# A change to a kernel

A Trainium2 kernel in raw Bass. Each change is traced through the code before it is run; then its result is given, and at the end why.

## The inputs

From the reference program:

~~~python
D_MODEL = 2048
BATCH = 1
SEQ = 256
DEPTH = 2
HEAD_DIM = 128
N_HEADS = 8
N_KV_HEADS = 2
IDX_HEADS = 16
IDX_DIM = 64
MAX_TOPK = 256
Q_BLOCK = 128
CONV_CH = 512
CONV_WIDTH = 31
MEM_LEN = 256
MEM_HEADS = 4
FFN_DIM = 4 * D_MODEL
ROPE_THETA = 500000.0
ROT_FRACTION = 4
N_BRANCH = 3
EPS = 1e-6
ATTN_DIM = N_HEADS * HEAD_DIM
KV_DIM = N_KV_HEADS * HEAD_DIM
MEM_DIM = MEM_HEADS * HEAD_DIM
SPLITS = (ATTN_DIM, KV_DIM, KV_DIM, IDX_HEADS * IDX_DIM, IDX_DIM, IDX_HEADS,
          2 * CONV_CH, MEM_DIM, N_BRANCH * D_MODEL)
N_IN = sum(SPLITS)
kernel_name = "hybrid_dsa_conformer_memory_gated_block"
_drawn_inputs = setup_inputs
def setup_inputs(seed: int = 0) -> dict:
    key = jax.random.key(seed)
    ks = jax.random.split(key, 32)
    def nrm(k, shape, fan_in, extra=1.0):
        return jax.random.normal(k, shape, jnp.float32) * (fan_in ** -0.5) * extra
    def gain(k, shape):
        return 1.0 + 0.1 * jax.random.normal(k, shape, jnp.float32)
    def bias(k, shape):
        return 0.02 * jax.random.normal(k, shape, jnp.float32)
    res_scale = (2 * DEPTH) ** -0.5
    x = jax.random.normal(ks[0], (BATCH, SEQ, D_MODEL), jnp.float32)
    mem = jax.random.normal(ks[1], (BATCH, MEM_LEN, D_MODEL), jnp.float32)
    offsets = jax.random.randint(ks[2], (BATCH, 1), 0, 1024, dtype=jnp.int32)
    positions = offsets + jnp.arange(SEQ, dtype=jnp.int32)[None, :]
    return {
        "x": x,
        "mem": mem,
        "positions": positions,
        "norm1_g": gain(ks[3], (DEPTH, D_MODEL)),
        "w_in": nrm(ks[4], (DEPTH, D_MODEL, N_IN), D_MODEL),
        "q_norm_g": gain(ks[5], (DEPTH, HEAD_DIM)),
        "k_norm_g": gain(ks[6], (DEPTH, HEAD_DIM)),
        "mem_norm_g": gain(ks[7], (DEPTH, D_MODEL)),
        "w_mem_kv": nrm(ks[8], (DEPTH, D_MODEL, 2 * MEM_DIM), D_MODEL),
        "mq_norm_g": gain(ks[9], (DEPTH, HEAD_DIM)),
        "mk_norm_g": gain(ks[10], (DEPTH, HEAD_DIM)),
        "conv_in_b": bias(ks[11], (DEPTH, 2 * CONV_CH)),
        "conv_w": nrm(ks[12], (DEPTH, CONV_WIDTH, CONV_CH), CONV_WIDTH),
        "conv_b": bias(ks[13], (DEPTH, CONV_CH)),
        "conv_ln_g": gain(ks[14], (DEPTH, CONV_CH)),
        "conv_ln_b": bias(ks[15], (DEPTH, CONV_CH)),
        "gate_b": bias(ks[16], (DEPTH, N_BRANCH * D_MODEL)),
        "w_attn_o": nrm(ks[17], (DEPTH, ATTN_DIM, D_MODEL), ATTN_DIM),
        "w_mem_o": nrm(ks[18], (DEPTH, MEM_DIM, D_MODEL), MEM_DIM),
        "w_conv_o": nrm(ks[19], (DEPTH, CONV_CH, D_MODEL), CONV_CH),
        "conv_o_b": bias(ks[20], (DEPTH, D_MODEL)),
        "w_out": nrm(ks[21], (DEPTH, D_MODEL, D_MODEL), D_MODEL, res_scale),
        "norm2_g": gain(ks[22], (DEPTH, D_MODEL)),
        "w_up": nrm(ks[23], (DEPTH, D_MODEL, FFN_DIM), D_MODEL),
        "w_down": nrm(ks[24], (DEPTH, FFN_DIM, D_MODEL), FFN_DIM, res_scale),
    }
def setup_inputs(seed=0):
    import zlib
    import numpy as np
    out = dict(_drawn_inputs(seed))
    spreads = {}
    factors = {'q_norm_g': 6.547,
     'k_norm_g': 6.44,
     'mem_norm_g': 8.0,
     'mq_norm_g': 8.0,
     'mk_norm_g': 8.0,
     'conv_in_b': 8.0,
     'conv_b': 5.302,
     'conv_ln_b': 8.0,
     'gate_b': 8.0,
     'conv_o_b': 7.017}
    for name, (base, spread) in spreads.items():
        noise = np.random.default_rng([zlib.crc32(name.encode()), seed]).standard_normal(out[name].shape)
        drawn = base * np.exp(spread * noise) if base else spread * noise
        out[name] = __import__('jax').numpy.asarray(drawn.astype(out[name].dtype))
    for name, factor in factors.items():
        out[name] = (out[name] * factor).astype(out[name].dtype)
    return out
~~~

## The kernel

This version passes the check below. Parts that the changes do not touch are left out, as marked.

~~~python
from contextlib import ExitStack, contextmanager
import numpy as np
import concourse.bass as bass
from concourse import mybir
F32 = mybir.dt.float32
F32R = mybir.dt.float32r
I32 = mybir.dt.int32
ALU = mybir.AluOpType
ACT = mybir.ActivationFunctionType
AX_X = mybir.AxisListType.X
P = 128
LAYERS = 2
SEQ = 256
T = SEQ // P
D = 2048
KT = D // P
HEAD = 128
HEADS, KV_HEADS, MEM_HEADS = 8, 2, 4
IDX_HEADS, IDX_DIM = 16, 64
TOPK = 64
CONV = 512
TAPS = 31
FFN = 4 * D
EPS = 1e-6
COL = 512
CB = D // COL
SCALE = float(HEAD) ** -0.5
# ... lines 28 to 39 left out
UNITS = 8
CHUNKS = 4
(G_IQ0, G_IKW, G_IQ1, G_GLUA, G_GLUG, G_MK, G_MV, G_MQ, G_KV, G_Q0, G_Q1) = range(FRONT)
PAIR = {g: i % 2 for i, g in enumerate((G_IQ1, G_GLUA, G_GLUG, G_MK, G_MV, G_MQ, G_KV, G_Q0, G_Q1))} | {G_IQ0: 1}
GROUPS = FRONT + 4 * CB + CB + 2 * FFN // COL
HALF_A, HALF_I = HEAD // 4 // 2, IDX_DIM // 4 // 2
# ... lines 46 to 50 left out
ROUND = 1.5 * 2.0 ** 23
PI_MAX = 3.1415925
UNSEEN = -(2.0 ** 127)
# ... lines 54 to 61 stand in the diff
INDEX_AT = 36
CONV_IN_FILL = [50, 51]
# ... lines 64 to 74 stand in the diff
    f += [(n, "ikw", t, 0) for t, n in enumerate(IKW_FILL)]
    f += [(n, "norm", CB - 1, t) for t, n in enumerate(NORM_FILL)]
    f += [(n, "k", h, 0) for h, n in enumerate(K_FILL)]
    f += [(MEM_FILL[t][i], "mem", t, i) for t in range(T) for i in range(KT // 4)]
    f += [(IQ_FILL[h][t], "iq", h, t) for h in range(2) for t in range(T)]
    f += [(n, "conv_in", t, 0) for t, n in enumerate(CONV_IN_FILL)]
    f += [(n, "mk", t, 0) for t, n in enumerate(MK_FILL)]
    f += [(n, "mq", t, 0) for t, n in enumerate(MQ_FILL)]
    f += [(Q_FILL[h][t], "q", h, t) for h in range(2) for t in range(T)]
# ... lines 84 to 90 stand in the diff
def fills_until(name):
# ... lines 92 to 104 stand in the diff
FREQ_A = [float(np.float32(THETA) ** (np.float32(-2.0 * i) / np.float32(2 * HALF_A))) for i in range(HALF_A)]
FREQ_I = [float(np.float32(THETA) ** (np.float32(-2.0 * i) / np.float32(2 * HALF_I))) for i in range(HALF_I)]
# ... lines 107 to 116 stand in the diff
              "hid_relu": 16, "hid_ready": 16},
    "merge": {"group": 4, "unit": 32, "acc0": 3, "acc1": 3, "fill": 2, "tp0": 1, "tp1": 1, "tp_hi": 2,
              "dve_step": 4, "bias_in": 32, "gate_in": 3, "gate_tanh": 3, "bias_used": 1,
# ... lines 120 to 123 left out
class Place:
# ... lines 125 to 130 left out
    def now(self, name):
        return self.base[name] + self.n[name]
    def next(self, name, by=1):
        self.n[name] += by
        self.counted.add(name)
        return self.now(name)
# ... lines 137 to 142 left out
    def emptied(self, name):
        b, k = self.mark[name]
        return b, self.base[f"tp{b}"] + k + 1
# ... lines 146 to 159 left out
def build(nc, x, mem, positions, norm1_g, w_in, q_norm_g, k_norm_g, mem_norm_g, w_mem_kv, mq_norm_g,
# ... lines 161 to 163 left out
    with ctx:
        kb = 1024
        base = (nc.sbuf_base + 31) // 32 * 32
        ctx.enter_context(nc.sbuf_tensor("arena", [P, nc.sbuf_usable_end - base - 64], mybir.dt.uint8))
        def at(name, shape, offset, dt=F32):
            n = 4
            for s in shape[1:]:
                n *= s
            assert base + offset + n <= nc.sbuf_usable_end, name
            return nc.alloc_sbuf_tensor_at(name, shape, dt, offset=base + int(offset))
# ... lines 174 to 176 left out
        hT_hi = at("hT_hi", [P, KT, SEQ], 64 * kb, F32R)
        hT_lo = at("hT_lo", [P, KT, SEQ], 80 * kb, F32R)
        bT_hi = at("bT_hi", [P, KT, SEQ], 96 * kb, F32R)
# ... lines 180 to 185 stand in the diff
        kT = at("kT", [P, KV_HEADS, SEQ], B + 24 * kb)
        s_buf = at("s_buf", [P, 3, T, SEQ], B + 26 * kb)
        X = 128 * kb
        x_tok = at("x_tok", [P, T, D], X)
        iq_tok = at("iq_tok", [P, T, IDX_HEADS, IDX_DIM], X)
        iqT = at("iqT", [P, IDX_HEADS // 2, SEQ], X + 8 * kb)
        mask = at("mask", [P, T, SEQ], X)
# ... lines 193 to 198 stand in the diff
        xg = at("xg", [P, 2, T, COL], W)
        wide = at("wide", [P, D], W)
        gain = at("gain", [P, D], W + 8 * kb)
        mk_tok = at("mk_tok", [P, T, MEM_HEADS, HEAD], W)
# ... lines 203 to 209 stand in the diff
        cT_lo = at("cT_lo", [P, CONV // P, SEQ], S + 26 * kb, F32R)
        oT_hi = at("oT_hi", [P, HEADS, SEQ], S + 30 * kb, F32R)
        oT_lo = at("oT_lo", [P, HEADS, SEQ], S + 38 * kb, F32R)
        moT_hi = at("moT_hi", [P, MEM_HEADS, SEQ], S + 46 * kb, F32R)
# ... lines 214 to 219 left out
        uT = at("uT", [P, CONV // P, TAPS - 1 + SEQ], S + 38 * kb)
        conv_acc = at("conv_acc", [P, CONV // P, SEQ], S + 54 * kb)
        glu_b = at("glu_b", [P, 2, CONV], S + 54 * kb)
        squares = at("squares", [P, T, COL], S + 58 * kb)
        tap_rows = at("tap_rows", [TAPS + 1, CONV], S + 58 * kb)
# ... lines 225 to 230 left out
        tapT = at("tapT", [P, CONV // P, TAPS + 1], S + 63 * kb)
# ... lines 232 to 242 left out
        head_gain = keep("head_gain", [P, 4, HEAD])
# ... lines 244 to 271 left out
        acc = ctx.enter_context(nc.psum_tensor("acc", [P, 2, T, COL], F32))
        tp = ctx.enter_context(nc.psum_tensor("tp", [P, 2, 4, P], F32))
        sc = ctx.enter_context(nc.psum_tensor("sc", [P, 2, T, SEQ], F32))
        x_park = nc.dram_tensor("x_park", (T, P, D), F32, kind="Internal").ap()
        def sem(name):
            return ctx.enter_context(nc.semaphore(name))
# ... lines 278 to 280 left out
        unit_done = sem("unit_done")
        acc_free = [sem(f"acc_free{i}") for i in range(2)]
        tp_full = sem("tp_full")
# ... lines 284 to 287 left out
        dve_step = sem("dve_step")
        act_step = sem("act_step")
        pool_step = sem("pool_step")
# ... lines 291 to 296 stand in the diff
        mem_in = sem("mem_in")
        front_in = sem("front_in")
        ln_in = sem("ln_in")
        bias_in = sem("bias_in")
# ... lines 301 to 306 left out
        scaled = sem("scaled")
# ... lines 308 to 313 left out
        chosen = sem("chosen")
        glu_here = sem("glu_here")
# ... lines 316 to 322 stand in the diff
        ln_scaled = sem("ln_scaled")
        y_tanh_ready = sem("y_tanh_ready")
# ... lines 325 to 339 left out
        NAMES = ["group", "unit", "acc0", "acc1", "fill", "tp0", "tp1", "tp_hi", "score", "sc0", "sc1",
                 "dve_step", "act_step", "pool_step",
# ... lines 342 to 348 stand in the diff
        chunked = {"p": P, "k": 4}
        v_in = w_in.rearrange("l (c k p) n -> l c p k n", **chunked)
# ... lines 351 to 359 left out
        mem_tokens = mem.rearrange("b (t p) d -> (b t) p d", p=P)
        out_tokens = out.rearrange("b (t p) d -> (b t) p d", p=P)
        def rows(row, parts=P):
            return row.partition_broadcast(parts)
# ... lines 364 to 376 left out
        def _(sp):
            here = Place(["unit"])
            def load(c, source):
# ... lines 380 to 385 stand in the diff
                    for c in range(CHUNKS):
                        load(c, view[l, c, :, :, c0:c0 + w])
                with sp.Fori(0, CB) as cb, here.loop("merge", cb, 0, CB):
# ... lines 389 to 405 left out
            sp.wait_ge(x_new, LAYERS * (CB + CB * FFN // D))
            sp.dma_start(out_tokens.rearrange("t p d -> p t d"), x_tok[:, :, :]).then_inc(out_done, 16)
            sp.wait_ge(out_done, 16)
        @block.tensor
        def _(pe):
            here = Place(NAMES)
            pe.sem_inc(unit_done, 4)
            for s in (*acc_free, *tp_free, *sc_free):
                pe.sem_inc(s, 1)
            pe.wait_ge(ready, 1)
            def unit(u, a_hi, a_lo, kts, w, pair, first, last):
                if first:
                    pe.wait_ge(acc_free[pair], here.next(f"acc{pair}"))
                pe.wait_ge(lo_ready, here.next("unit") + 8)
# ... lines 420 to 427 left out
                mm.then_inc(unit_done, 1)
            def fill(name, tiles):
# ... lines 430 to 436 left out
                mm.then_inc(tp_full, 1)
            def emptied(*names):
                for name in names:
                    b, value = here.emptied(name)
                    pe.wait_ge(tp_free[b], value)
            def emptied_before(n):
                for i in range(n):
                    b = (here.bank + i) % 2
                    pe.wait_ge(tp_free[b], here.now(f"tp{b}") + 1)
            def norm_fill(b, t):
                if t == 0:
                    pe.wait_ge(scaled, here.next("scaled"))
# ... lines 449 to 453 left out
            def ikw_unit(u, first, last):
                if first:
                    pe.wait_ge(sc_free[0], here.next("sc0"))
                pe.wait_ge(lo_ready, here.next("unit") + 8)
# ... lines 458 to 464 left out
                mm.then_inc(unit_done, 1)
# ... lines 466 to 471 left out
            def head_output(j):
                emptied(("p", j, 0))
                b = here.fill(("o", j, 0))
                pe.wait_ge(tp_free[b], here.now(f"tp{b}"))
                o = tp[:, b, 0:2, :].rearrange("p a d -> p (a d)")
                for kt in range(T):
                    if j < MEM_HEADS:
# ... lines 479 to 484 stand in the diff
                for _, what, i, j in [f for f in FILLS if f[0] == n]:
                    name = (what, i, j)
                    if what == "taps":
                        pe.wait_ge(front_in, here.next("front_in", 16 * FRONT_DMAS))
                        pe.sem_inc(waited, 1)
# ... lines 490 to 496 left out
                    elif what == "mem":
                        if j == 0:
                            pe.wait_ge(scaled, here.next("scaled"))
# ... lines 500 to 508 left out
                    elif what == "conv_in":
                        if i == 0:
                            pe.wait_ge(glu_done, here.next("glu_done"))
# ... lines 512 to 521 left out
                        if j == 0:
                            pe.wait_ge(rows_ready, here.next("rows_ready"))
                        fill(name, [q_tok[:, j, h] for h in range(4 * i, 4 * i + 4)])
# ... lines 525 to 530 stand in the diff
                            pe.wait_ge(swish_done, here.next("swish_done"))
                        fill(name, [y_tok[:, i, c * P:(c + 1) * P] for c in range(CONV // P)])
                    elif what == "p":
# ... lines 534 to 554 left out
            def merge(first):
                for m in range(4 * UNITS):
# ... lines 557 to 560 left out
                    elif m < 26:
# ... lines 562 to 564 left out
                        unit(m % 8, cT_hi, cT_lo, (2 * u, 2 * u + 1), COL, 0, u == 0, u == 1)
                    elif m < 28:
                        if first and m == 26:
                            emptied(("o", MEM_HEADS - 1, 0))
# ... lines 569 to 577 stand in the diff
                    else:
                        merged_fill(m - 7)
# ... lines 580 to 612 left out
            with pe.Fori(0, LAYERS) as l, here.loop("layer", l, 0, LAYERS):
                for n in range(FRONT * UNITS):
                    g, u = divmod(n, UNITS)
                    if n == 0:
# ... lines 617 to 624 stand in the diff
                    else:
                        unit(u, *a, (2 * u, 2 * u + 1), COL, PAIR[g], u == 0, u == UNITS - 1)
                    side(n)
# ... lines 628 to 642 left out
        def _(act):
            here = Place(NAMES)
            def alone():
                act.sem_inc(waited, 1)
            def split(u, w):
                c = u // 2
                if u % 2 == 0:
                    if u == 0:
                        here.next("group")
                    act.wait_ge(landed[c], here.now("group") * 16)
                act.wait_ge(unit_done, here.next("unit"))
                act.activation(hi[:, u % 4, :, 0:w], raw[:, c, 2 * (u % 2):2 * (u % 2) + 2, 0:w],
                               ACT.Copy).then_inc(hi_ready, 1)
            def take(name, out_ap, n=4, w=P, scale=1.0):
                act.wait_ge(tp_full, here.next("fill"))
                b = here.fill(name)
                act.activation(out_ap, tp[:, b, 0:n, 0:w], ACT.Copy, scale=scale).then_inc(tp_free[b], 1)
            def take_high(name, out_ap, n=4, scale=1.0):
                act.wait_ge(tp_full, here.next("fill"))
                b = here.fill(name)
                act.activation(out_ap, tp[:, b, 0:n, :], ACT.Copy, scale=scale).then_inc(tp_hi, 1)
            def square_sum(source, sums):
                if here.n["squared"] or here.base["squared"].__class__ is not int:
                    act.wait_ge(squared, here.now("squared"))
# ... lines 667 to 677 left out
            def block_done(e):
                act.wait_ge(unit_done, origin[0] + e + 5)
            def side(n):
                for _, what, i, j in [f for f in FILLS if f[0] + EMPTY_AFTER == n]:
# ... lines 682 to 687 left out
                    elif what == "ikw":
                        act.wait_ge(tp_full, here.next("fill"))
# ... lines 690 to 693 left out
                        act.sem_inc(tp_free[b], 1)
# ... lines 695 to 700 left out
                    elif what == "conv_in":
                        if i == 0:
                            act.wait_ge(pad_ready, here.next("pad_ready"))
# ... lines 704 to 712 left out
                    elif what == "conv_out":
                        take(name, y_tok[:, i].rearrange("p (c s) -> p c s", s=P))
# ... lines 715 to 720 stand in the diff
                        take_high(name, o.rearrange("p (t s) -> p t s", t=T), n=2)
                if n == X_SQUARES:
                    x_squares(CB - 1)
                if n == IKW_TAKEN:
# ... lines 725 to 727 left out
                    act.sem_inc(sc_free[0], 1)
                for i, g in enumerate((G_IQ0, G_IQ1)):
                    if n == IQ_TAKEN[i]:
# ... lines 731 to 734 left out
                        for t in range(T):
                            ins = act.activation(iq_tok[:, t, 8 * i:8 * i + 8, :].rearrange("p h d -> p (h d)"),
                                                 acc[:, PAIR[g], t], ACT.Copy, scale=rstd[:, 0, t:t + 1])
                        ins.then_inc(acc_free[PAIR[g]], 1)
                if n in MEM_SQUARES:
                    act.wait_ge(mem_in, here.next("mem_in", 16))
# ... lines 741 to 752 left out
                if n == GLU_TANH:
                    act.wait_ge(glu_here, here.next("glu_here"))
                    act.activation(glu_g[:, :, :], glu_g[:, :, :], ACT.Tanh, scale=0.5).then_inc(glu_tanh, 1)
                if n in ROWS_TAKEN:
# ... lines 757 to 764 left out
                    for t in range(T):
                        act.activation(squares[:, t, 0:heads * HEAD], acc[:, PAIR[g], t, 0:heads * HEAD],
                                       ACT.Square, scale=rstd[:, kind, t:t + 1])
                        ins = act.activation(dest[:, t].rearrange("p h d -> p (h d)"), acc[:, PAIR[g], t],
# ... lines 769 to 774 left out
                if n == MV_TAKEN:
                    block_done(G_MV * UNITS + 7)
                    for t in range(T):
                        ins = act.activation(mv_tok[:, t].rearrange("p h d -> p (h d)"), acc[:, PAIR[G_MV], t],
# ... lines 779 to 793 left out
                if n == Y_TANH:
                    act.wait_ge(ln_scaled, here.next("ln_scaled"))
                    act.activation(y_tanh[:, :, :], y_tok[:, :, :], ACT.Tanh, scale=0.5).then_inc(y_tanh_ready, 1)
            def merged_take(t, cols):
                if t in range(T):
                    act.wait_ge(tp_full, here.next("fill"))
# ... lines 800 to 814 left out
            def x_squares(b):
                act.wait_ge(scaled, here.next("scaled"))
                for t in range(T):
                    square_sum(x_tok[:, t, b * COL:(b + 1) * COL], sq_sum[:, t, b:b + 1])
            def mlp(first, last):
                for m in range(8 * UNITS):
# ... lines 821 to 826 left out
                    if r == 0 and b in range(CB):
# ... lines 828 to 830 left out
                        for t in range(T):
                            ins = act.activation(hidden[:, b % 2, t], acc[:, (1, 0)[b % 2], t], ACT.Relu,
                                                 scale=rstd[:, 2, t:t + 1])
                        ins.then_inc(hid_relu, 1)
                        act.wait_ge(hid_relu, here.next("hid_relu"))
                        act.sem_inc(acc_free[(1, 0)[b % 2]], 1)
                    b, t = divmod(m - 15, UNITS)
                    if b in range(CB) and t in range(T):
                        take_high(("hidden", b, t), bT_hi[:, 4 * b:4 * b + 4, t * P:(t + 1) * P])
                    if last:
# ... lines 841 to 846 stand in the diff
            act.activation(sin[:, :, :], angle[:, :, :], ACT.Sin).then_inc(act_step, 1)
            act.activation(cos[:, :, :], fold[:, :, :], ACT.Sin, scale=-1.0,
# ... lines 849 to 875 left out
        def _(dve):
            here = Place(NAMES)
            origin = [0]
            def step(ins):
                ins.then_inc(dve_step, 1)
                here.next("dve_step")
            def settle(back=0):
                dve.wait_ge(dve_step, here.now("dve_step") - back)
            def link(ins):
                step(ins)
                settle()
            def alone():
                dve.sem_inc(waited, 1)
            def split(u, w):
                dve.wait_ge(hi_ready, here.next("unit"))
                dve.tensor_tensor(lo[:, u % 4, :, 0:w], raw[:, u // 2, 2 * (u % 2):2 * (u % 2) + 2, 0:w],
                                  hi[:, u % 4, :, 0:w].bitcast(F32), ALU.subtract).then_inc(lo_ready, 1)
            def take_low(name, dst, src, n=4, scale=None):
                b = here.fill(name)
                dve.wait_ge(tp_hi, here.next("tp_hi"))
                if scale is None:
                    ins = dve.tensor_tensor(dst, tp[:, b, 0:n, :], src.bitcast(F32), ALU.subtract)
                else:
                    ins = dve.scalar_tensor_tensor(dst, tp[:, b, 0:n, :], scale, src.bitcast(F32), ALU.mult,
                                                   ALU.subtract)
                ins.then_inc(tp_free[b], 1)
            def means(kind, sums):
                dve.wait_ge(squared, here.next("squared", T * CB))
                link(dve.tensor_reduce(mean_sq[:, kind], sums[:, :, :], AX_X, ALU.add))
                dve.tensor_scalar(mean_sq[:, kind], mean_sq[:, kind], 1.0 / D, EPS, ALU.mult,
                                  ALU.add).then_inc(mean_ready, 1)
# ... lines 907 to 910 left out
            def scale_block(b):
                cols = slice(b * COL, (b + 1) * COL)
                dve.tensor_tensor(xg[:, b % 2], x_tok[:, :, cols], over(gain[:, cols], 1, T),
                                  ALU.mult).then_inc(scaled, 1)
            def x_side(m):
                for b, n in enumerate(X_BLOCK_DONE):
                    if m == n:
                        if b == 0:
                            dve.wait_ge(gain_in, here.next("gain_in", 16))
# ... lines 920 to 922 left out
            def block_done(e):
                dve.wait_ge(unit_done, origin[0] + e + 5)
            def conv_taps(n):
                k = n - CONV_AT
                if k not in range(TAPS):
                    return
                if k == 0:
# ... lines 930 to 942 stand in the diff
                    settle()
                    dve.sem_inc(conv_done, 1)
# ... lines 945 to 958 left out
            def head(j):
                r = j % 3
                dve.wait_ge(sc_full, here.next("score"))
                if j >= 3:
                    dve.wait_ge(tp_full, fill_count[("p", j - 3, 0)] + here.base["fill"])
                if j < MEM_HEADS:
                    ins = dve.tensor_scalar(s_buf[:, r], sc[:, j % 2], SCALE, None, ALU.mult)
                else:
                    if j == MEM_HEADS:
                        dve.wait_ge(causal_done, here.next("causal_done"))
                    ins = dve.scalar_tensor_tensor(s_buf[:, r], sc[:, j % 2], SCALE, mask[:, :, :], ALU.mult,
                                                   ALU.add)
                ins.then_inc(sc_free[j % 2], 1)
                here.next(f"sc{j % 2}")
                dve.wait_ge(sc_free[j % 2], here.now(f"sc{j % 2}") + 1)
                dve.tensor_reduce(neg_max[:, r], s_buf[:, r], AX_X, ALU.max, negate=True).then_inc(logits, 1)
            def side(n):
# ... lines 976 to 1003 left out
                if n - INDEX_AT - EMPTY_AFTER in range(IDX_HEADS):
# ... lines 1005 to 1010 left out
                    for t in range(T):
                        w = iw[:, t, s:s + 1]
                        if s == 0:
                            ins = dve.tensor_scalar(index[:, t], relu[:, 0, t], w, None, ALU.mult)
                        else:
                            ins = dve.scalar_tensor_tensor(index[:, t], relu[:, s % 2, t], w, index[:, t],
# ... lines 1017 to 1020 left out
                if n == GLU_A_TAKEN:
# ... lines 1022 to 1024 left out
                    for t in range(T):
                        ins = dve.scalar_tensor_tensor(glu_a[:, t], acc[:, PAIR[G_GLUA], t], rstd[:, 0, t:t + 1],
                                                       glu_b[:, 0], ALU.mult, ALU.add)
                    ins.then_inc(acc_free[PAIR[G_GLUA]], 1)
                if n == GLU_G_TAKEN:
                    block_done(G_GLUG * UNITS + 7)
                    for t in range(T):
                        ins = dve.scalar_tensor_tensor(glu_g[:, t], acc[:, PAIR[G_GLUG], t], rstd[:, 0, t:t + 1],
# ... lines 1033 to 1077 left out
                if n == LN_APPLY:
                    dve.wait_ge(ln_root, here.next("ln_root"))
                    for t in range(T):
                        ins = dve.tensor_scalar(y_tok[:, t], y_tok[:, t], mean_var[:, t, 0:1], ln_rstd[:, t:t + 1],
# ... lines 1082 to 1097 left out
            def merge(first, c):
                for m in range(4 * UNITS):
# ... lines 1100 to 1107 left out
                    if m in GATE_TAKEN:
# ... lines 1109 to 1112 left out
                        for t in range(T):
                            ins = dve.scalar_tensor_tensor(gates[:, i, t], acc[:, (1, 0, 1)[i], t],
# ... lines 1115 to 1133 left out
            def add_block(b, pair, e):
                block_done(e)
                xb = x_tok[:, :, b * COL:(b + 1) * COL]
                dve.tensor_tensor(xb, acc[:, pair], xb, ALU.add).then_inc(x_new, 1)
                dve.wait_ge(x_new, here.next("x_new"))
                dve.sem_inc(acc_free[pair], 1)
            def mlp(first, last):
                for m in range(8 * UNITS):
# ... lines 1142 to 1151 left out
                    if r == 0 and b in range(CB):
                        dve.wait_ge(hid_relu, here.next("hid_relu"))
                        dve.tensor_tensor(hidden[:, b % 2], hidden[:, b % 2], hidden[:, b % 2],
                                          ALU.mult).then_inc(hid_ready, 1)
# ... lines 1156 to 1166 left out
            dve.sem_inc(lo_ready, 8)
# ... lines 1168 to 1174 left out
            link(dve.tensor_scalar(turns[:, :, :], turns[:, :, :], ROUND, None, ALU.subtract))
            for part in (PI_1, PI_2, PI_3):
                link(dve.scalar_tensor_tensor(angle[:, :, :], turns[:, :, :], -part, angle[:, :, :],
                                              ALU.mult, ALU.add))
# ... lines 1179 to 1186 stand in the diff
                scale_block(b)
                if b >= 1:
                    for t in range(T):
# ... lines 1190 to 1224 left out
        def _(pool):
            here = Place(NAMES)
            def link(ins):
                ins.then_inc(pool_step, 1)
                pool.wait_ge(pool_step, here.next("pool_step"))
                alone()
            def alone():
                pool.sem_inc(waited, 1)
            def rotate(rows_, half, f0):
# ... lines 1234 to 1242 left out
                link(pool.tensor_tensor(a, a, bs, ALU.subtract))
                return pool.tensor_tensor(b, b, as_, ALU.add)
            def root(kind):
                pool.wait_ge(mean_ready, here.next("mean_ready"))
# ... lines 1247 to 1252 stand in the diff
                    pool.wait_ge(ik_here, here.next("ik_here", T))
                    alone()
                    link(pool.tensor_scalar(iw[:, :, :], ikw_tok[:, :, IDX_DIM:IKW], IDX_SCALE, None, ALU.mult))
                    link(rotate(ikw_tok[:, :, 0:IDX_DIM].unsqueeze(2), HALF_I, HALF_A))
                    pool.tensor_copy(ik_twice[:, :, :, :], over(ikw_tok[:, :, 0:IDX_DIM], 2, 2)
                                     ).then_inc(ik_turned, 1)
                if n == MEM_FILL[0][-1] + 1:
                    pool.wait_ge(tp_full, here.now("fill") + fills_until(("mem", 0, KT // 4 - 1)))
                    alone()
                    pool.dma_start(wide[:, :], mem_tokens[1]).then_inc(mem_in, 16)
                if n in IQ_TAKEN:
                    i = IQ_TAKEN.index(n)
                    pair = PAIR[(G_IQ0, G_IQ1)[i]]
                    pool.wait_ge(acc_free[pair], here.now(f"acc{pair}") + 2)
                    alone()
                    rotate(iq_tok[:, :, 8 * i:8 * i + 8], HALF_I, HALF_A).then_inc(iq_turned, 1)
                if n - 1 in ROWS_TAKEN:
# ... lines 1270 to 1272 left out
                    if k == 0:
                        pool.wait_ge(front_in, here.next("front_in", 16 * FRONT_DMAS))
# ... lines 1275 to 1280 left out
                    ins = pool.tensor_tensor(dest, dest, g, ALU.mult)
                    if k >= 2:
                        link(ins)
                        ins = rotate(dest, HALF_A, 0)
                    ins.then_inc(rows_ready, 1)
# ... lines 1286 to 1297 left out
                if n == MASK_FREE:
                    pool.wait_ge(relu_used, here.now("relu_used"))
# ... lines 1300 to 1305 stand in the diff
                                       ).then_inc(ln_root, 1)
                if n == LN_APPLY:
                    pool.wait_ge(ln_in, here.next("ln_in", 32))
                    pool.wait_ge(ln_done, here.next("ln_done"))
                    link(pool.tensor_tensor(y_tok[:, :, :], y_tok[:, :, :], over(ln_g[:, :], 1, T), ALU.mult))
                    pool.tensor_tensor(y_tok[:, :, :], y_tok[:, :, :], over(ln_b[:, :], 1, T),
                                       ALU.add).then_inc(ln_scaled, 1)
            def biases(l, c):
                alone()
                pool.dma_start(gate_bias[:, :, :], rows(v_gb[l, :, bass.ds(c, COL)])).then_inc(bias_in, 16)
# ... lines 1316 to 1322 stand in the diff
            pool.wait_ge(pool_step, 1)
            pool.affine_select(out=ident[:, :], in_=ident[:, :], compare_op=ALU.not_equal, fill=1.0, base=0,
# ... lines 1325 to 1332 left out
            for b in range(CB):
                pool.wait_ge(x_in[b], 16)
            here.next("fill", T * (CB - 1))
            here.next("scaled", CB - 1)
            with pool.Fori(0, LAYERS) as l, here.loop("layer", l, 0, LAYERS):
                pool.wait_ge(squared, here.now("squared") + T * CB)
# ... lines 1339 to 1356 stand in the diff
                for m in range(4 * UNITS):
                    side(FRONT * UNITS + m, l)
                    if m == BIAS_AT:
                        pool.wait_ge(rows_ready, here.next("rows_ready", len(ROWS)))
                        pool.wait_ge(ln_stat, here.now("ln_stat"))
                        biases(l, 0)
                with pool.Fori(1, CB) as c, here.loop("merge", c, 1, CB - 1):
                    pool.wait_ge(bias_used, here.next("bias_used"))
                    biases(l, c * COL)
                    here.next("fill", T)
# ... lines 1367 to 1371 left out
                pool.wait_ge(tp_full, here.next("fill", len(FILLS) + T))
                alone()
                pool.dma_start(gain[:, :], rows(norm2_g[l])).then_inc(gain_in, 16)
                root(2)
                here.next("fill", T * CB + T * CB * FFN // D + T * (CB - 1))
                pool.wait_ge(scaled, here.next("scaled", T + CB))
# ... lines 1378 to 1384 stand in the diff
def kernel(**inputs):
    import numpy as _np
# ... lines 1387 to 1399 left out
~~~

## The check

Each version is built for the chip and then run in the instruction-level simulator with its race detector on. The run must end, and the outputs must be finite and agree with the reference within bounds. A version can fail by a data race, a semaphore race, a deadlock, NaN or inf, wrong values, a read of memory that it has not written, or a refusal by the build. The simulator fills memory that was never written with NaN and refuses most reads of bytes that still belong to an earlier tile.

## Change 1, to the kernel above

~~~diff
--- before.py
+++ after.py
@@ -54,8 +54,9 @@
 TAKEN = -1.5 * 2.0 ** 127
 BIG = 1e30
 NORM_FILL = [2, 3]
-MEM_FILL = [[12, 13, 14, 15], [24, 25, 26, 27]]
-TAPS_FILL = 8
+MEM_FILL = [[27, 28, 29, 30], [38, 39, 40, 41]]
+TAPS_FILL = 33
+MEM_LOAD = 18
 IKW_FILL = [20, 21]
 IK_FILL = 28
 IQ_FILL = [[16, 17], [31, 32]]
@@ -64,11 +65,12 @@
 MK_FILL = [57, 58]
 MQ_FILL = [73, 74]
 K_FILL = [81, 82]
-Q_FILL = [[86, 87], [94, 95]]
-CONV_OUT_FILL = [88, 89]
-CONV_ROW_FILL = [104, 105]
-HEAD_AT = [79 + 2 * j for j in range(4)] + [90 + 2 * j for j in range(8)]
-CONV_AT, CONV_STEPS = 56, 4
+Q_FILL = [[89, 90], [97, 99]]
+CONV_OUT_FILL = [92, 94]
+CONV_ROW_FILL = [106, 107]
+HEAD_AT = [79 + 2 * j for j in range(4)] + [93 + 2 * j for j in range(8)]
+CONV_AT = 56
+DVE_TILES = 3
 TOPK_AT = 58
 def front_fills():
     f = [(TAPS_FILL, "taps", 0, 0), (IK_FILL, "ik", 0, 0)]
@@ -84,7 +86,7 @@
     f += [(n, "conv_out", t, 0) for t, n in enumerate(CONV_OUT_FILL)]
     f += [(n, "conv_row", t, 0) for t, n in enumerate(CONV_ROW_FILL)]
     f += [(b + 5, "p", j, 0) for j, b in enumerate(HEAD_AT)]
-    f += [(b + 7, "o", j, 0) for j, b in enumerate(HEAD_AT)]
+    f += [(b + 8, "o", j, 0) for j, b in enumerate(HEAD_AT)]
     return sorted(f)
 FILLS = front_fills()
 EMPTY_AFTER = 4
@@ -92,13 +94,13 @@
     return [f[1:] for f in FILLS].index(name) + 1
 IKW_TAKEN, IQ_TAKEN = 19, [12, 27]
 X_SQUARES, X_MEAN = 5, 6
-MEM_SQUARES, MEM_SCALED, MEM_MEAN = [9, 21], [10, 22], 22
+MEM_SQUARES, MEM_SCALED, MEM_MEAN = [24, 35], [25, 36], 36
 GLU_A_TAKEN, GLU_G_TAKEN, GLU_TANH = 36, 44, 45
 ROWS_TAKEN = [52, 68, 76, 84, 92]
 MV_TAKEN = 60
 MASK_FREE = 60
-LN_STATS, LN_APPLY, Y_TANH = 94, 96, 99
-GATE_TAKEN, GATE_TANH = [12, 20, 28], [13, 21, 29]
+LN_STATS, LN_APPLY, Y_TANH = 98, 99, 103
+GATE_TAKEN, GATE_TANH = [12, 20, 27], [13, 21, 28]
 X_BLOCK_DONE = [12 + 8 * b for b in range(CB - 1)]
 BIAS_AT = 8
 FRONT_DMAS = 7
@@ -107,10 +109,10 @@
 PER = {
     "layer": {"group": GROUPS, "unit": GROUPS * UNITS, "acc0": 35, "acc1": 35, "fill": 112, "tp0": 56, "tp1": 56,
               "tp_hi": 78, "score": 28, "sc0": 15, "sc1": 14, "squared": 24, "x_new": 20,
-              "dve_step": 184, "pool_step": 46, "gain_in": 48, "mem_in": 32, "front_in": 16 * FRONT_DMAS,
+              "dve_step": 153, "pool_step": 106, "gain_in": 48, "mem_in": 32, "front_in": 16 * FRONT_DMAS,
               "ln_in": 32, "bias_in": 32 * CB, "parked": 32, "x_back": 16, "mean_ready": 3, "rstd_ready": 3,
               "scaled": 10, "ik_here": 2, "ikwT_here": 1, "ik_turned": 1, "iq_turned": 2, "relu_used": IDX_HEADS, "causal_done": 2, "chosen": 1,
-              "glu_here": 1, "glu_tanh": 1, "glu_done": 1, "pad_ready": 1, "conv_done": 1, "ln_stat": 1,
+              "glu_here": 1, "glu_tanh": 1, "glu_done": 1, "pad_ready": 1, "conv_done": 1, "conv_start": 1, "conv_rest": 1, "ln_stat": 1,
               "ln_root": 1, "ln_done": 1, "ln_scaled": 1, "y_tanh_ready": 1, "swish_done": 1, "rows_here": 5,
               "head_mean": 5, "rows_ready": 5, "logits": 12, "exps": 12, "inv_ready": 12, "probs": 12,
               "gate_in": 12, "gate_tanh": 12, "bias_used": CB, "merged_ready": CB,
@@ -180,6 +182,7 @@
         bT_lo = at("bT_lo", [P, KT, SEQ], 112 * kb, F32R)
         B = 96 * kb
         mqT = at("mqT", [P, MEM_HEADS, SEQ], B)
+        attn_pT = at("attn_pT", [P, 2, T, SEQ], B)
         q_tok = at("q_tok", [P, T, HEADS, HEAD], B + 4 * kb)
         qT = at("qT", [P, HEADS, SEQ], B + 12 * kb)
         kv_tok = at("kv_tok", [P, T, 2 * KV_HEADS, HEAD], B + 20 * kb)
@@ -193,6 +196,7 @@
         ln_g = at("ln_g", [P, CONV], X + 2 * kb)
         ln_b = at("ln_b", [P, CONV], X + 4 * kb)
         y_tok = at("y_tok", [P, T, CONV], X + 6 * kb)
+        tap_part = at("tap_part", [P, SEQ], X + 10 * kb)
         y_tanh = at("y_tanh", [P, T, CONV], X + 12 * kb)
         S = 144 * kb
         W = S + 6 * kb
@@ -203,7 +207,7 @@
         mkT = at("mkT", [P, MEM_HEADS, SEQ], W + 4 * kb)
         mv_tok = at("mv_tok", [P, T, MEM_HEADS, HEAD], W + 8 * kb)
         mq_tok = at("mq_tok", [P, T, MEM_HEADS, HEAD], W + 12 * kb)
-        pT = at("pT", [P, 2, T, SEQ], W + 12 * kb)
+        mem_pT = at("mem_pT", [P, 2, T, SEQ], W + 12 * kb)
         gates = at("gates", [P, 3, T, COL], W)
         merged = at("merged", [P, T, COL], W + 12 * kb)
         cT_hi = at("cT_hi", [P, CONV // P, SEQ], S + 22 * kb, F32R)
@@ -291,6 +295,7 @@
         ready = sem("ready")
         waited = sem("waited")
         x_in = [sem(f"x_in{b}") for b in range(CB)]
+        first_gain = [sem(f"first_gain{b}") for b in range(CB)]
         pos_in = sem("pos_in")
         ikwT_here = sem("ikwT_here")
         gain_in = sem("gain_in")
@@ -316,7 +321,9 @@
         glu_tanh = sem("glu_tanh")
         glu_done = sem("glu_done")
         pad_ready = sem("pad_ready")
+        conv_start = sem("conv_start")
         conv_done = sem("conv_done")
+        conv_rest = sem("conv_rest")
         ln_stat = sem("ln_stat")
         ln_root = sem("ln_root")
         ln_done = sem("ln_done")
@@ -342,7 +349,7 @@
                  "gain_in", "mem_in", "front_in", "ln_in", "bias_in", "parked", "x_back", "squared",
                  "mean_ready", "rstd_ready", "scaled", "ik_here", "ik_turned", "iq_turned",
                  "relu_ready", "relu_used", "causal_done", "chosen", "glu_here", "glu_tanh", "glu_done",
-                 "pad_ready", "conv_done", "ln_stat", "ln_root", "ln_done", "ln_scaled", "y_tanh_ready",
+                 "pad_ready", "conv_done", "conv_start", "conv_rest", "ln_stat", "ln_root", "ln_done", "ln_scaled", "y_tanh_ready",
                  "swish_done", "rows_here", "head_mean", "rows_ready", "logits", "exps",
                  "inv_ready", "probs", "gate_in", "gate_tanh", "bias_used", "merged_ready",
                  "x_new", "ikwT_here", "hid_relu", "hid_ready"]
@@ -380,6 +387,7 @@
                 sp.wait_ge(lo_ready, here.next("unit", 2))
                 sp.sem_inc(waited, 1)
                 sp.dma_start(raw[:, c, :, 0:source.shape[-1]], source).then_inc(landed[c], 16)
+            sp.wait_ge(x_in[1], 16)
             with sp.Fori(0, LAYERS) as l, here.loop("layer", l, 0, LAYERS):
                 for g in range(FRONT):
                     view, c0, w = FRONT_SRC[g]
@@ -479,6 +487,7 @@
                         v = mv_tok[:, kt, j]
                     else:
                         v = kv_tok[:, kt, KV_HEADS + (j - MEM_HEADS) // (HEADS // KV_HEADS)]
+                    pT = mem_pT if j < MEM_HEADS else attn_pT
                     mm = pe.matmul(o, v, pT[:, j % 2, kt, :], start=(kt == 0), stop=(kt == T - 1))
                 mm.then_inc(tp_full, 1)
             def side(n):
@@ -525,6 +534,7 @@
                     elif what == "conv_out":
                         if i == 0:
                             pe.wait_ge(conv_done, here.next("conv_done"))
+                            pe.wait_ge(conv_rest, here.next("conv_rest"))
                         fill(name, [conv_acc[:, c, i * P:(i + 1) * P] for c in range(CONV // P)])
                     elif what == "conv_row":
                         if i == 0:
@@ -569,9 +579,9 @@
                         u = m - 26
                         unit(m % 8, moT_hi, moT_lo, (2 * u, 2 * u + 1), COL, 1, u == 0, u == 1)
                     else:
-                        if first and m == 28:
-                            emptied(("o", MEM_HEADS + HEADS - 1, 0))
                         u = m - 28
+                        if first:
+                            emptied(("o", MEM_HEADS + 2 * u + 1, 0))
                         unit(m % 8, oT_hi, oT_lo, (2 * u, 2 * u + 1), COL, 0, u == 0, u == 3)
                     if first:
                         side(FRONT * UNITS + m)
@@ -617,8 +627,8 @@
                         emptied_before(2)
                     if n == 6:
                         emptied(("norm", CB - 1, 0), ("norm", CB - 1, 1))
-                    if n == G_MK * UNITS:
-                        emptied(("mem", 1, 3))
+                    if g == G_MK and u % 2 == 0:
+                        emptied(("mem", 1, u // 2))
                     a = (bT_hi, bT_lo) if g in (G_MK, G_MV) else (hT_hi, hT_lo)
                     if g == G_IKW:
                         ikw_unit(u, u == 0, u == UNITS - 1)
@@ -715,6 +725,7 @@
                     elif what == "conv_row":
                         take_high(name, cT_hi[:, :, cols], scale=0.5)
                     elif what == "p":
+                        pT = mem_pT if i < MEM_HEADS else attn_pT
                         take(name, pT[:, i % 2].rearrange("p k (t s) -> p (k t) s", t=T))
                     elif what == "o":
                         o = moT_hi[:, i] if i < MEM_HEADS else oT_hi[:, i - MEM_HEADS]
@@ -841,6 +852,8 @@
                         x_side(m - CB * UNITS)
             origin = [0]
             for b in range(CB):
+                act.dma_start(gain[:, b * COL:(b + 1) * COL],
+                              rows(norm1_g[0, b * COL:(b + 1) * COL])).then_inc(first_gain[b], 16)
                 act.dma_start(x_tok[:, :, b * COL:(b + 1) * COL],
                               x_rows[:, :, b * COL:(b + 1) * COL]).then_inc(x_in[b], 16)
             act.wait_ge(ready, 4)
@@ -930,13 +943,14 @@
                     for name in (("taps", 0, 0), ("conv_in", 1, 0)):
                         b, value = here.emptied(name)
                         dve.wait_ge(tp_free[b], value)
-                for c in range(CONV // P):
+                    dve.sem_inc(conv_start, 1)
+                for c in range(DVE_TILES):
                     src = uT[:, c, k:k + SEQ]
                     if k == 0:
                         step(dve.tensor_scalar(conv_acc[:, c], src, tapT[:, c, 0:1], tapT[:, c, TAPS:TAPS + 1],
                                                ALU.mult, ALU.add))
                     else:
-                        settle(CONV // P - 1)
+                        settle(DVE_TILES - 1)
                         step(dve.scalar_tensor_tensor(conv_acc[:, c], src, tapT[:, c, k:k + 1], conv_acc[:, c],
                                                       ALU.mult, ALU.add))
                 if k == TAPS - 1:
@@ -1179,8 +1193,8 @@
             link(dve.tensor_scalar(angle[:, :, :], angle[:, :, :], PI_MAX, -PI_MAX, ALU.min, ALU.max))
             dve.scalar_tensor_tensor(fold[:, :, :], angle[:, :, :], -1.0, angle[:, :, :], ALU.mult,
                                      ALU.max).then_inc(ready, 1)
-            dve.wait_ge(gain_in, here.next("gain_in", 16))
             for b in range(CB):
+                dve.wait_ge(first_gain[b], 16)
                 dve.wait_ge(x_in[b], 16)
                 if b >= 2:
                     dve.wait_ge(tp_full, T * (b - 1))
@@ -1247,6 +1261,20 @@
                 pool.tensor_tensor(rstd[:, kind], mean_sq[:, kind], minus_half[:, 0:T],
                                    ALU.pow).then_inc(rstd_ready, 1)
             def side(n, l):
+                if n == MEM_LOAD + EMPTY_AFTER:
+                    pool.wait_ge(unit_done, here.now("unit") + 5 + MEM_LOAD)
+                    alone()
+                    pool.wait_ge(scaled, here.next("scaled"))
+                    alone()
+                    pool.dma_start(gain[:, :], rows(mem_norm_g[l])).then_inc(gain_in, 16)
+                    pool.wait_ge(tp_full, here.now("fill") + fills_until(("norm", CB - 1, T - 1)))
+                    alone()
+                    pool.dma_start(wide[:, :], mem_tokens[0]).then_inc(mem_in, 16)
+                    pool.dma_start(tap_rows[0:TAPS, :], conv_w[l]).then_inc(front_in, 16)
+                    pool.dma_start(tap_rows[TAPS:TAPS + 1, :], conv_b[l].unsqueeze(0)).then_inc(front_in, 16)
+                    pool.dma_start(glu_b[:, :, :], rows(conv_in_b.rearrange("l (i n) -> l i n", i=2)[l])).then_inc(front_in, 16)
+                    for i, g in enumerate((q_norm_g, k_norm_g, mq_norm_g, mk_norm_g)):
+                        pool.dma_start(head_gain[:, i], rows(g[l])).then_inc(front_in, 16)
                 if n == MEM_MEAN + 1:
                     root(1)
                 if n == IKW_FILL[-1] + EMPTY_AFTER:
@@ -1300,6 +1328,21 @@
                     alone()
                     pool.dma_start(ln_g[:, :], rows(conv_ln_g[l])).then_inc(ln_in, 16)
                     pool.dma_start(ln_b[:, :], rows(conv_ln_b[l])).then_inc(ln_in, 16)
+                k = n - CONV_AT
+                if k in range(TAPS):
+                    c = DVE_TILES
+                    if k == 0:
+                        pool.wait_ge(conv_start, here.next("conv_start"))
+                        alone()
+                        link(pool.tensor_scalar(conv_acc[:, c], uT[:, c, 0:SEQ], tapT[:, c, 0:1],
+                                                tapT[:, c, TAPS:TAPS + 1], ALU.mult, ALU.add))
+                    else:
+                        link(pool.tensor_scalar(tap_part[:, :], uT[:, c, k:k + SEQ], tapT[:, c, k:k + 1], None, ALU.mult))
+                        ins = pool.tensor_tensor(conv_acc[:, c], conv_acc[:, c], tap_part[:, :], ALU.add)
+                        if k < TAPS - 1:
+                            link(ins)
+                        else:
+                            ins.then_inc(conv_rest, 1)
                 if n == LN_STATS:
                     pool.wait_ge(ln_stat, here.next("ln_stat"))
                     pool.tensor_tensor(ln_rstd[:, :], ln_rstd[:, :], minus_half[:, 0:T], ALU.pow
@@ -1316,7 +1359,6 @@
                 pool.dma_start(conv_bias[:, :], rows(conv_o_b[l, bass.ds(c, COL)])).then_inc(bias_in, 16)
             pool.dma_start(pos_i[:, :], positions.rearrange("b (t p) -> p (b t)", p=P),
                            allow_slow_non_contiguous=True).then_inc(pos_in, 16)
-            pool.dma_start(gain[:, :], rows(norm1_g[0])).then_inc(gain_in, 16)
             link0 = pool.memset(ident[:, :], 0.0)
             link0.then_inc(pool_step, 1)
             here.next("pool_step")
@@ -1339,18 +1381,7 @@
                 alone()
                 for t in range(T):
                     pool.dma_start(x_park[t], x_tok[:, t]).then_inc(parked, 16)
-                pool.dma_start(tap_rows[0:TAPS, :], conv_w[l]).then_inc(front_in, 16)
-                pool.dma_start(tap_rows[TAPS:TAPS + 1, :], conv_b[l].unsqueeze(0)).then_inc(front_in, 16)
-                pool.dma_start(glu_b[:, :, :], rows(conv_in_b.rearrange("l (i n) -> l i n", i=2)[l])).then_inc(front_in, 16)
-                for i, g in enumerate((q_norm_g, k_norm_g, mq_norm_g, mk_norm_g)):
-                    pool.dma_start(head_gain[:, i], rows(g[l])).then_inc(front_in, 16)
                 pool.memset(uT[:, :, 0:TAPS - 1], 0.0).then_inc(pad_ready, 1)
-                pool.wait_ge(scaled, here.next("scaled"))
-                alone()
-                pool.dma_start(gain[:, :], rows(mem_norm_g[l])).then_inc(gain_in, 16)
-                pool.wait_ge(tp_full, here.now("fill") + fills_until(("norm", CB - 1, T - 1)))
-                alone()
-                pool.dma_start(wide[:, :], mem_tokens[0]).then_inc(mem_in, 16)
                 root(0)
                 for n in range(FRONT * UNITS):
                     side(n, l)
@@ -1378,7 +1409,7 @@
                 alone()
                 pool.dma_start(gain[:, :], rows(norm1_g[LAYERS - 1 - l])).then_inc(gain_in, 16)
                 here.next("scaled", CB - 1)
-            pool.wait_ge(gain_in, here.next("gain_in", 16))
+            pool.wait_ge(gain_in, here.now("gain_in"))
 INPUTS = ["x", "mem", "positions", "norm1_g", "w_in", "q_norm_g", "k_norm_g", "mem_norm_g", "w_mem_kv", "mq_norm_g",
           "mk_norm_g", "conv_in_b", "conv_w", "conv_b", "conv_ln_g", "conv_ln_b", "gate_b", "w_attn_o", "w_mem_o",
           "w_conv_o", "conv_o_b", "w_out", "norm2_g", "w_up", "w_down"]
~~~

### Trace

**Step 1. Diff, hunk by hunk.**
- Schedule: `MEM_FILL`, `TAPS_FILL` and `MEM_*` move later; `Q_FILL`, `CONV_OUT_FILL` = [92, 94], `CONV_ROW_FILL`, `HEAD_AT` move; `DVE_TILES` = 3; "o" fills go from b+7 to b+8; `LN_STATS, LN_APPLY, Y_TANH` go from 94, 96, 99 to 98, 99, 103; third gate to 27/28; `BIAS_AT` stays 8.
- `PER`: `dve_step` 153, `pool_step` 106, new `conv_start`, `conv_rest`.
- Buffers: `attn_pT` at B, `tap_part` at X+10 KiB, `pT` becomes `mem_pT`.
- Semaphores: `first_gain[4]`, `conv_start`, `conv_rest`.
- SP waits `x_in[1]` before its loop.
- PE: chosen `pT`, wait on `conv_rest`, finer `emptied` for "o" and "mem".
- ACT: loads the first gain in blocks; chosen `pT`.
- DVE: three conv tiles, `conv_start`, `first_gain` waits.
- Pool: mem and front loads move into `side` at 22; conv tile 3 added; first `gain` DMA removed; last wait becomes `now`.

**Step 2. Step counts.** DVE saves one step for each of 31 taps: 184 − 31 = 153. Pool links once at k=0, twice for k=1..29 and once at k=30: 60, and 46 + 60 = 106. `settle(DVE_TILES - 1)` leaves the two steps issued since the same tile's last tap. All agree.

**Step 3. `gain_in`.** The removed DMA contributed 16, and the removed DVE wait consumed 16. In layer 0 the mem gain is now the first increment, to 16, then norm2 32, next norm1 48, which matches 48 per layer. `first_gain[b]` is waited for before `scale_block(b)`. Pool rewrites `gain` only after a wait on `scaled`, so DVE's reads come first.

**Step 4. Moved loads at Pool n=22.** Does `wide` (W) overwrite `xg` early? The wait on `fills_until(("norm", CB - 1, T - 1))` stands before the DMA. `tap_rows`, `glu_b` and `head_gain` are loaded at 22; PE transposes the taps at 33 after `front_in` reaches 112. ACT takes mem at 24 after `mem_in`; the second load at 31 waits for mem fill (0,3), issued at 30. No wait points forward in these lines.

**Step 5. `emptied(("mem", 1, u // 2))`.** At n=40, 42, 44, 46 the names were filled at 38, 39, 40, 41, each marked earlier. Units 2v and 2v+1 read k tiles 4v..4v+3, which fill v wrote. PE at 40 needs ACT side 42; `split` there needs unit 38 done, which is behind PE. It closes.

**Step 6. `tap_part` over `iqT`.** `iqT` covers X+8..X+16 KiB, so `tap_part` lies on pair 2. PE's index reads run at 36 to 51. Pool's first write is at n=57, after `conv_start`. DVE increments that at n=56, after its index steps at 40 to 55 and its wait for conv_in 1 (fill 51) to be emptied. PE matmuls complete in program order, so the `iqT` reads of pair 2 precede. `y_tok` ends at X+10 and `y_tanh` starts at X+12, so there is no neighbour overlap.

**Step 7. Pool's conv tile.** `conv_acc[:, 3]` lies on the second half of `glu_b`, read by DVE at 44; conv_in depends on `glu_done`, so `conv_start` follows that read. Both Pool operations are linked in turn, so the Trainium skill's warning that the Q7 cores are not ordered by consecutive Pool instructions is met. The last add increments `conv_rest`, and PE waits for it and for `conv_done`. Operands are SBUF fp32.

**Step 8. `attn_pT` over `mqT`.** Memory-head scores end at n=85; the first `attn_pT` write follows fill p4 at 98. On reuse, p(j+2) is filled at H+9 and o(j) at H+8 in PE order, and ACT waits for that fill's `tp_full`. This closes with one slot to spare.

**Step 9. "o" and PE merge.** At m=28..31 the names are heads 5, 7, 9, 11, filled at 103, 107, 111, 115; the last is emptied at side 119 = m 31, where `split` needs unit 115. Unit 119 is not needed for it. For head 8 PE at 101 needs q(1,1), filled at 99 and taken at ACT side 103; the lines placing ACT's exponentials are left out, so this remains unproved, without a visible cycle.

**Step 10. `BIAS_AT` against `LN_STATS`.** Pool's merge loop runs `side(FRONT * UNITS + m, l)` and then, at m=8, that is n=96:
`pool.wait_ge(ln_stat, here.now("ln_stat"))`.
Only `side` at `n == LN_STATS` calls `here.next("ln_stat")`. Before, 94 < 96: the count was already 1, so in layer 0 the wait asked for `ln_stat` ≥ 1. Now `LN_STATS` is 98, reached at m=10. At m=8 `now` still gives 0 in layer 0, and 1 in layer 1, the value left by layer 0. The wait is met at once in both layers. It no longer says that this layer's conv results were transposed.

**Step 11. What that wait protected.** `biases(l, 0)` issues DMAs into `gate_bias` (three rows of COL, 6 KiB) and `conv_bias` (2 KiB). Their allocation is left out. The printed map gives strong evidence: in the merge, `gates` and `merged` fill W..S+22, cT, oT and moT (moT_hi at S+46, moT_lo by symmetry at S+50) run to S+54, and what follows up to S+62 is exactly 8 KiB, holding `conv_acc` at S+54..58 and `squares` at S+58..62. The two waits before `biases` fit those two buffers: `rows_ready` for `squares`, `ln_stat` for `conv_acc`.

**Step 12. Does another line order it?** PE reads `conv_acc` at fills 92 and 94. Pool's last printed wait tied to the front before 96 is the row work at n=93 (`n - 1 in ROWS_TAKEN`, 92), which depends on Q1 rows finished at unit 87, plus `rows_ready`, which Pool itself increments. `conv_rest` is something Pool sends, not a wait. Could left-out Pool lines about heads help? Head 4's score is at PE n=93 and head 5's at 95; a wait at Pool side ≤ 96 on head 4's score would cover fill 92 only, and among the scores covering fill 94 would need head 5's, one slot later. The printed `ln_stat` wait was the explicit ordering with conv_out, through DVE's statistics, and it is now too early. The bias DMA can therefore land while PE still reads `conv_acc`, or before it does.

**Step 13. Remaining timing.** Gate 27 waits for unit 23, exactly what `split` 27 already requires. Conv_row 106/107 is taken at 110/111, ahead of units 112/113. Conv_out is emptied at 96 and 98, so statistics at 98 have their takes.

**Step 14. Weighing.** The counts, new tile, new probability buffer and moved loads close. The fault is the stale `here.now("ln_stat")`: two slots of movement leave the bias DMA unordered with PE's `conv_acc` reads. The race detector should report it in layer 0, ahead of any comparison of values, though an overwritten `conv_acc` could also give wrong values. The uncertainty is the unseen placement of the bias buffers. The expected failure is a data race.

Verdict before the run: it fails with a data race (chance of passing: 8 in 100).

### Result

The version failed with a data race.

~~~text
RaceCondition: Single-core race (core 0)
WRITE(gate_bias_101) without proper synchronization with prior op READ(conv_acc_94) which is PE instruction #1255, but this WRITE is only synchronized with PE instructions through #1204. The current op is SDMA packets on SWDGE queue 0 (qPoolDynamic) engines 0,1,2,3,4,5,6,7,8,9,10,11,12,13,14,15 (#15 on engine 0).
Prior Instruction I-2963 :  PE Matmult wait:S[tp_free1]>=R[PE_tmp_2940] out=[dt.float32@tp_set+512:[[1024, 128], [1, 128]]] in=[dt.float32@ident_105_set:[[128, 128], [1, 128]], dt.float32@conv_acc_94_set:[[1024, 128], [1, 128]]] start_tensor_calc=True stop_tensor_calc=True is_transpose=True tile_size=(128, 128) tile_position=(0, 0) 
Current Instruction I-14563 :  PL DMACopy out=[dt.float32@gate_bias_101_set:[[1536, 128], [512, 3], [1, 512]], R64[Pool_bcreg0_lo:Pool_bcreg0_hi]] in=[dt.float32@in_gate_b_set:R[Pool_tmp_14561][[0, 128], [2048, 3], [1, 512]], R64[Pool_bcreg0_lo:Pool_bcreg0_hi]] queue=qPoolDynamic mode=Copy oob_is_err=True cce_op=AluOpType.bypass single_packet=False ant_dge_precooked=False  update:S[bias_in]+=16
~~~

## Trying a fix

Step 10 found it, and steps 11 and 12 named its victim: the `gate_bias` DMA is ordered only through PE #1204, while the transpose reading `conv_acc` is #1255. Pool must count `ln_stat` before `biases`; `BIAS_AT = 10` puts that wait after slot 98's `next`.

~~~diff
--- before.py
+++ after.py
@@ -103,5 +103,5 @@
 GATE_TAKEN, GATE_TANH = [12, 20, 27], [13, 21, 28]
 X_BLOCK_DONE = [12 + 8 * b for b in range(CB - 1)]
-BIAS_AT = 8
+BIAS_AT = 10
 FRONT_DMAS = 7
 FREQ_A = [float(np.float32(THETA) ** (np.float32(-2.0 * i) / np.float32(2 * HALF_A))) for i in range(HALF_A)]
~~~

At m=10, `side(98, l)` runs first and counts `ln_stat`, so `biases(l, 0)` follows this layer's statistics and thereby both conv_out transposes. DVE posts `ln_stat` at 98 and takes the first gate at m=12, n=100, so no cycle is visible. No count or allocation changes. The risk is a second fault after slot 96 or in layer 1, which the first race hid, or a left-out wait on `bias_in` before m=10. A pass is likely. Chance of passing: 80 in 100.

The patched version passed the check.

The run confirms that loading the biases at slot 98 removes the race; the patched version was not run on a chip. The patch cures the fault and moves `biases(l, 0)` two slots later, from 96 to 98. "both conv_out transposes" should read both conv_out fills, of four transposes each. "Pool must count `ln_stat`" is too strong: any wait ordered after those reads would do. That DVE posts `ln_stat` at 98, after both fills are taken, rests on left-out lines.

## Why change 1 failed

The rule is in the code: a wait on `now` with nothing added means this layer's event only where `next` has been called first. Before the change `LN_STATS` at 94 came ahead of slot 96, which protected the bias load.

A chip could be harmed too (not run): the Trainium skill's architecture overview says that engines run in parallel and unsynchronised access to the same memory is a real hazard.

The trace in hindsight. The forecast before the first run was right, and step 10 decided it. Step 3 is false where it says "Pool rewrites `gain` only after a wait on `scaled`": the printed wait just before the norm2 load is on `tp_full`. Step 14 is false in "two slots of movement": `LN_STATS` moved by four slots, from 94 to 98, and now stands two slots after the bias load at 96. Step 11 placed `gate_bias` by inference from the map, since its allocation is left out; the message confirms the overlap with `conv_acc`. Step 12 left open whether unseen head waits cover fill 92; the result settles that they do not, because the reported read has no offset and so fits the first conv_out fill. Step 9, and the gate wait in step 13, rested on left-out lines; the patched version has the same lines and shows no fault there in the simulator.

To carry over. When schedule constants move, check every wait whose value comes from `now`, with or without something added: the calls of `next` that its value counts on must still come before it in the same engine's walk. If one of them now comes later, the wait asks for an earlier value and no longer covers the event it was meant for, which is a fault where nothing else orders the two accesses.
